# A change to a kernel

A Trainium2 kernel in raw Bass. Each change is traced through the code before it is run; then its result is given, and at the end why.

## The inputs

From the reference program:

~~~python
D_MODEL = 1024
BATCH = 1
SEQ = 1024
DEPTH = 1
DEC_BATCH = 1
DEC_SEQ = 32
PAST_LEN = 128
CHUNK = 64
Q_BLOCK = 128
RMS_EPS = 1e-6
NEG_INF = -1e30
MLA_HEADS = 8
QK_NOPE = 64
QK_ROPE = 32
QK_DIM = QK_NOPE + QK_ROPE
V_DIM = 64
Q_LORA = 256
KV_LORA = 128
ROPE_BASE = 10000.0
ATTN_SCALE = QK_DIM ** -0.5
RWKV_HEADS = 8
RWKV_HEAD = 64
RWKV_DIM = RWKV_HEADS * RWKV_HEAD
W_LORA = 64
A_LORA = 64
G_LORA = 128
LN_X_EPS = 64e-5
N_BRANCH = 2
BRANCH_DIM = 512
MLA_COLS = Q_LORA + KV_LORA + QK_ROPE
RWKV_COLS = 3 * RWKV_DIM + W_LORA + A_LORA + G_LORA
GATE_COLS = N_BRANCH * D_MODEL
IN_COLS = MLA_COLS + RWKV_COLS + GATE_COLS
N_GROUPS = 4
EXPERTS_PER_GROUP = 8
N_EXPERTS = N_GROUPS * EXPERTS_PER_GROUP
EXPERT_FF = 256
TOP_K = 2
MOE_BLOCK = 128
kernel_name = "hybrid_mla_rwkv7_hiermoe_stream_step"
~~~

The reference program's inputs, by name, type and shape:

~~~text
x_prompt: float32 [1, 1024, 1024]
x_sample: float32 [1, 32, 1024]
cache_kv_latent: float32 [1, 1, 128, 128]
cache_k_rope: float32 [1, 1, 128, 32]
state_wkv: float32 [1, 1, 8, 64, 64]
state_shift: float32 [1, 1, 1, 1792]
norm_mix_g: float32 [1, 1024]
w_in: float32 [1, 1024, 4256]
q_norm_g: float32 [1, 256]
w_uq: float32 [1, 256, 8, 96]
kv_norm_g: float32 [1, 128]
w_ukv: float32 [1, 128, 8, 128]
q_head_norm_g: float32 [1, 96]
k_head_norm_g: float32 [1, 96]
rwkv_mu: float32 [1, 1792]
rwkv_w0: float32 [1, 512]
rwkv_w2: float32 [1, 64, 512]
rwkv_a0: float32 [1, 512]
rwkv_a2: float32 [1, 64, 512]
rwkv_g2: float32 [1, 128, 512]
rwkv_k_k: float32 [1, 512]
rwkv_k_a: float32 [1, 512]
rwkv_r_k: float32 [1, 8, 64]
rwkv_lnx_g: float32 [1, 512]
rwkv_lnx_b: float32 [1, 512]
w_out: float32 [1, 2, 512, 1024]
norm_ffn_g: float32 [1, 1024]
w_router_group: float32 [1, 1024, 4]
b_router_group: float32 [1, 4]
w_router_expert: float32 [1, 1024, 4, 8]
b_router_expert: float32 [1, 4, 8]
w_expert_gate: float32 [1, 32, 1024, 256]
w_expert_up: float32 [1, 32, 1024, 256]
w_expert_down: float32 [1, 32, 256, 1024]
~~~

## The kernel

This version passes the check below. Parts that the changes do not touch are left out, as marked.

~~~python
import math
from contextlib import ExitStack
import concourse.bass as bass
from concourse import mybir
F32 = mybir.dt.float32
I32 = mybir.dt.int32
U32 = mybir.dt.uint32
ALU = mybir.AluOpType
ACT = mybir.ActivationFunctionType
AX = mybir.AxisListType.X
P = 128
D = 1024
DC = D // P
SEQ, DEC, PAST = 1024, 32, 128
NPT = SEQ // P
NT = NPT + 1
PAST_TILE = NT
EPS = 1e-6
H, NOPE, ROPE, VD = 8, 64, 32, 64
# ... lines 20 to 22 left out
MLA = QL + KL + ROPE
NEG = -1e30
HB = H // 2
RD, RH = 512, 64
ZC = 1792
ZT = ZC // P
W_LORA = 64
PAIRS = RD // P
# ... lines 31 to 41 left out
START = 1
class InOrder:
    def __init__(self, eng, sem):
        self.eng, self.sem, self.n = eng, sem, 0
# ... lines 46 to 52 left out
def at(x, t):
    s = x[bass.ds(t, 1)]
    names = "bcdef"[:len(s.shape) - 2]
    return s.rearrange("o a " + " ".join(names) + " -> (o a) " + " ".join(names))
# ... lines 57 to 78 left out
def inputs_stage(nc, io, early):
    HK = H * QK // 2
    with ExitStack() as c:
        sb = lambda n, s: c.enter_context(nc.sbuf_tensor("a_" + n, s, F32))
        sems = []
        def sem(n):
            sems.append(c.enter_context(nc.semaphore("a_" + n)))
            return sems[-1]
        banks = [c.enter_context(nc.psum_tensor(f"a_ps{i}", [P, 512], F32)) for i in range(8)]
# ... lines 88 to 102 left out
        hT = [sb(f"hT{j}", [P, DC, P]) for j in range(2)]
# ... lines 104 to 121 left out
        (w_in, first_in, past_in, consts_in, ones_set, dve_step,
         x_squared, r_ms, r_root, r_ready, spread_done, h_ready, z_done, z_copied, zm_ready, row_kept,
         p1_done, p1_copied, lat_ss, lat_ms, lat_root, c_ready, cT_done, cT_copied, qkv_done, qkv_copied, head_ms, head_root,
         qk_ready, qkT_done, qkT_copied, lat_stored, v_stored, qk_stored, zm_stored, shift_stored) = (sem(n) for n in (
# ... lines 126 to 129 left out
        x_in, xT_in, h_stored = ([sem(f"{n}{j}") for j in range(2)] for n in ("x_in", "xT_in", "h_stored"))
        wz_in = [sem(f"wz_in{n}") for n in range(4)]
# ... lines 132 to 141 left out
        def _(sp):
# ... lines 143 to 150 left out
            def store_h(t):
                sp.wait_ge(h_ready, t + 1)
                sp.dma_start(io["hT_d"][t], hT[t % 2][:]).then_inc(h_stored[t % 2], 16)
# ... lines 154 to 168 left out
            def load_for_mixing():
# ... lines 170 to 172 left out
                for dst, src in mixing_consts(early, io):
                    sp.dma_start(dst, src).then_inc(early["consts_in"], 16)
                sp.dma_start(early["zm"][0], io["zm_d"][0]).then_inc(early["zm_in0"], 16)
                sp.dma_start(early["hT"][0][:], io["hT_d"][0]).then_inc(early["hT_in0"], 16)
                sp.dma_start(early["wg"][0][:], io["w_gates"][:, :, 0:512]).then_inc(early["wg_in0"], 16)
# ... lines 178 to 184 left out
            for dst, src in ((wq[:], io["w_uq"]), (trigs[:], io["trig"].rearrange("t p n -> p t n")),
# ... lines 186 to 190 left out
                sp.dma_start(dst, src).then_inc(consts_in, 16)
# ... lines 192 to 230 left out
        def _(dve):
# ... lines 232 to 250 left out
            def shifted(t):
# ... lines 252 to 264 left out
                if t == NT - 1:
                    dve.tensor_copy(zlast[:, 1, :], zt[:, :, DEC]).then_inc(row_kept, 1)
# ... lines 267 to 319 left out
            dve.wait_ge(consts_in, 16 * 8)
# ... lines 321 to 336 left out
        def _(act):
# ... lines 338 to 343 left out
            def copy_p1(t):
                act.wait_ge(p1_done, t + 1)
                act.wait_ge(c_ready, turn(t))
                act.activation(p1[:], banks[P1_BANK][:, 0:MLA], ACT.Copy).then_inc(p1_copied, 1)
# ... lines 348 to 354 left out
            def copy_z(t, n):
# ... lines 356 to 359 left out
                act.activation(z[t % 2][:, g:g + k, 1:], banks[Z_BANKS[n % 2]][:, 0:k * P].rearrange("p (a b) -> p a b", a=k),
                               ACT.Copy).then_inc(z_copied, 1)
            def copy_cT(t):
                act.wait_ge(cT_done, turn(t) + 1)
                a = 2 if t == PAST_T else 0
                act.activation(cT[:, a:, :], banks[C_BANK][:, a * P:3 * P].rearrange("p (a b) -> p a b", b=P),
                               ACT.Copy).then_inc(cT_copied, 1)
# ... lines 367 to 383 left out
            def copy_turned(t):
# ... lines 385 to 387 left out
                for n, (b, h) in enumerate(turned_banks(t)):
                    act.wait_ge(qkT_done, turns_before(t) + n + 1)
                    act.activation(qkT[:, first + h:first + h + 4, :], banks[b][0:QK, :], ACT.Copy).then_inc(qkT_copied, 1)
# ... lines 391 to 490 left out
                turn_heads(t)
def mixing(nc, io, early):
# ... lines 493 to 499 stand in the diff
    there = lambda t: 0 <= t < NT
    with ExitStack() as c:
        sb = lambda n, s: c.enter_context(nc.sbuf_tensor("b_" + n, s, F32))
        sems = []
        def sem(n):
            sems.append(c.enter_context(nc.semaphore("b_" + n)))
            return sems[-1]
# ... lines 507 to 520 stand in the diff
        la = sb("la", [P, P])
        sg = sb("sg", [P, P])
        kk = sb("kk", [P, PAIRS, P])
        kn = sb("kn", [P, PAIRS, P])
# ... lines 525 to 536 left out
        rkk = kn
        tok = [sb(f"tok{j}", [P, 3, RD]) for j in range(2)]
        bon = [sb(f"bon{j}", [P, H]) for j in range(2)]
# ... lines 540 to 555 left out
        (set_done, lora_in, kk_sq, lora_done, gate_done, gate_copied, w_sum, w_sig, a_sum, a_sig, nn_ready, nn_root,
         cs_ready, e_ready, inverse_ready, feats_ready, v_turned, v_copied, rows_done, rows_copied, bon_done, bon_copied, wc_ready,
         gram_done, gram_copied, T_ready, U_ready, low_done, low_copied, merge_done, merged, x_done, x_copied, w_done, w_copied,
         y_done, y_copied, d_done, s_ready, var_ready, var_root, out_ready, ob_stored, state_out, state_stored,
         logits_done, logits_copied, bonus_ready, lower_copied, U_begun, no_logits, dve_step) = (sem(n) for n in (
             "set_done lora_in kk_sq lora_done gate_done gate_copied w_sum w_sig a_sum a_sig nn_ready nn_root "
             "cs_ready e_ready inverse_ready feats_ready v_turned v_copied rows_done rows_copied bon_done bon_copied wc_ready "
             "gram_done gram_copied T_ready U_ready low_done low_copied merge_done merged x_done x_copied w_done w_copied "
# ... lines 564 to 570 stand in the diff
        CONSTS = 11
        def after(eng, sem, n):
# ... lines 573 to 579 stand in the diff
        parts_upto = lambda q: (q // NT * NT - q // NT + q % NT) * DC + q // NT * 2
        fill_upto = lambda s: sum(fill_of(i, k) for i in range(-1, s + 1) for k in range(2 * NL))
        stores_upto = lambda q: 16 * sum(1 if tile_of(i) < LAST else len(QUADS) for i in range(q % 2, q, 2))
        def fill_of(s, k):
            return 3 if s < 0 else FILL_OF[k]
        @block.sync
        def _(sp):
            def load_hT(q):
# ... lines 588 to 596 stand in the diff
                sp.dma_start(zms[n % 2][:], io["zm_d"][n]).then_inc(zm_in[n % 2], 16)
            def store_logits(q):
                sp.wait_ge(logits_copied, q + 1)
                if tile_of(q) < LAST:
                    sp.dma_start(io["gate_d"][tile_of(q), :, unit_of(q), :], logits[q % 2][:]).then_inc(logits_stored[q % 2], 16)
                    return
                for n, rows in enumerate(QUADS):
                    sp.dma_start(io["gate_d"][LAST, 0:DEC, unit_of(q), n * FOLDED:(n + 1) * FOLDED],
                                 logits[q % 2][rows, 0:FOLDED]).then_inc(logits_stored[q % 2], 16)
            for n in range(2):
                sp.dma_start(io["gate_d"][LAST, DEC:, 2 * n:2 * n + 2, :], io["x"][LAST, DEC:, :].rearrange("p (a b) -> p a b", a=2)).then_inc(no_logits, 16)
# ... lines 608 to 613 stand in the diff
                    sp.wait_ge(out_ready, s - 1)
                    sp.dma_start(io["ob_d"][s - 2], y[:]).then_inc(ob_stored, 16)
                for _ in range(6):
                    if q < ITEMS and parts_upto(q + 1) <= fill_upto(s):
# ... lines 618 to 625 stand in the diff
                if s == LAST:
                    sp.wait_ge(bon_done, NT)
                    sp.wait_ge(v_turned, NT)
                    load_head(sp, io, early, 0, 0, early["head_in0"])
# ... lines 630 to 632 left out
            sp.dma_start(io["ob_d"][LAST], y[:]).then_inc(ob_stored, 16)
            sp.wait_ge(state_out, 2)
            sp.dma_start(io["wkv"][1], grown[:]).then_inc(state_stored, 16)
# ... lines 636 to 642 stand in the diff
            pool.memset(bias[:, 0:1], CENTRE)
            pool.memset(bias[:, 1:2], -CENTRE)
            pool.memset(one[:], 1.0)
# ... lines 646 to 648 left out
        def _(dve):
            step = InOrder(dve, dve_step)
            dve.wait_ge(consts_in, 16 * CONSTS)
            dve.wait_ge(set_done, 1)
            step(dve.tensor_tensor(ident64[:], ident[:, 0:HALF_T], ident[:, HALF_T:], ALU.add))
            col = lambda a, n: spread(a.unsqueeze(2), [P, n, P])
            r_of, k_of = lambda n: zms[n % 2][:, 0:PAIRS], lambda n: zms[n % 2][:, PAIRS:2 * PAIRS]
            heads = lambda a: spread(a.unsqueeze(2), [P, H, RH])
            def keys_squared(n):
                dve.wait_ge(zm_in[n % 2], 16 * (n // 2 + 1))
                after(dve, bon_done, n)
                step(dve.tensor_tensor(kk[:], k_of(n), col(k_k, PAIRS), ALU.mult))
                dve.tensor_tensor(kn[:], kk[:], kk[:], ALU.mult).then_inc(kk_sq, 1)
            def sums(n):
# ... lines 663 to 669 stand in the diff
                for p in range(PAIRS):
                    ins = dve.tensor_tensor_scan(cs[:, p, :], one[:], sig[:, p, :], 0.0, ALU.mult, ALU.add)
                step(ins)
# ... lines 673 to 685 left out
            def scaled_ar(n):
# ... lines 687 to 691 left out
                dve.tensor_tensor(rkk[:], rkk[:], col(r_k, PAIRS), ALU.mult).then_inc(feats_ready, 1)
# ... lines 693 to 735 left out
            def variance(t):
# ... lines 737 to 739 left out
                dve.tensor_scalar(st[:, 1], st[:, 1], 1.0 / RH, GN_EPS, ALU.mult, ALU.add).then_inc(var_ready, 1)
            def bonuses(t):
                dve.wait_ge(v_copied, t + 1)
                dve.wait_ge(bon_copied, t + 1)
# ... lines 744 to 819 left out
        def _(act):
            act.wait_ge(set_done, 1)
            def lora(n):
                act.wait_ge(zm_in[n % 2], 16 * (n // 2 + 1))
# ... lines 824 to 832 left out
            def key_root(n):
                act.wait_ge(nn_ready, n + 1)
                act.activation(kn[:], kn[:], ACT.Sqrt).then_inc(nn_root, 1)
            def decay(n):
# ... lines 837 to 841 left out
                rows = P if n < LAST else DEC
                act.activation(wc[n % 3][:], cs[:, :, rows - 1], ACT.Exp, scale=-KAPPA).then_inc(wc_ready, 1)
            def gate(n):
                act.wait_ge(gate_done, n + 1)
                after(act, out_ready, n - 2)
                act.activation(gs[n % 3][:], banks[C0][:], ACT.Copy).then_inc(gate_copied, 1)
            def values(n):
# ... lines 849 to 851 left out
                act.activation(tok[n % 2][:, 2, :], banks[XD][:], ACT.Copy).then_inc(v_copied, 1)
            def rows(n):
                act.wait_ge(rows_done, n + 1)
                after(act, d_done, n - 1)
                act.activation(tok[n % 2][:, 0, :], banks[C0][:], ACT.Copy)
                act.activation(tok[n % 2][:, 1, :], banks[C1][:], ACT.Copy).then_inc(rows_copied, 1)
# ... lines 858 to 864 stand in the diff
            def copy_w(t):
                act.wait_ge(w_done, t + 1)
                act.activation(W[:], banks[WY][:], ACT.Copy).then_inc(w_copied, 1)
            def copy_lower(t):
# ... lines 869 to 872 left out
                act.activation(U_right[HALF_T:, h:, :], U[t % 2][HALF_T:, 0:h, :], ACT.Copy).then_inc(lower_copied, 1)
            def copy_y(t):
                act.wait_ge(y_done, t + 1)
                after(act, ob_stored, 16 * t)
                act.activation(y[:], banks[WY][:].rearrange("p (h d) -> p h d", h=H), ACT.Copy).then_inc(y_copied, 1)
# ... lines 878 to 881 left out
            def copy_logits():
                q = done[0]
# ... lines 884 to 890 stand in the diff
                    copy_logits()
            issued = 0
# ... lines 893 to 925 left out
        def _(pe):
            pe.wait_ge(consts_in, 16 * CONSTS)
            pe.wait_ge(set_done, 1)
            filled = [0, 0]
            def fill(count):
                for _ in range(count):
                    q, part = filled
                    if q == ITEMS:
                        return
                    u = unit_of(q)
# ... lines 936 to 949 stand in the diff
                        mm.then_inc(logits_done, 1)
            def lora(n):
                pe.wait_ge(lora_in, n + 1)
                after(pe, gram_copied, PAIRS * n)
                for p in range(PAIRS):
                    cols = slice(p * P, (p + 1) * P)
                    pe.matmul(banks[C0][:, cols], wa2[0:W_LORA, cols], la[0:W_LORA, :], start=True, stop=True)
# ... lines 957 to 970 stand in the diff
            def rows(n):
                pe.wait_ge(inverse_ready, n + 1)
                pe.wait_ge(gate_copied, n + 1)
                pe.wait_ge(a_sum, n + 1)
                for p in range(PAIRS):
                    cols = slice(p * P, (p + 1) * P)
                    pe.transpose(banks[C0][:, cols], kt[:, p, :], ident[:])
                    mm = pe.transpose(banks[C1][:, cols], bt[:, p, :], ident[:])
# ... lines 979 to 987 stand in the diff
                    pe.wait_ge(feats_ready, n + 1)
                    pe.wait_ge(rows_copied, n + 1)
                else:
                    pe.wait_ge(gram_copied, PAIRS * n + p)
                for j in range(2):
                    bank = banks[(C0, C1)[j]]
                    f = slice(RH * j, RH * j + RH)
                    pe.matmul(bank[:, 0:2 * P], bt[f, p, :], art[n % 2][f, p, :], start=True, stop=True)
                    mm = pe.matmul(bank[:, 2 * P:], kt[f, p, :], art[n % 2][f, p, :], start=True, stop=True)
                mm.then_inc(gram_done, 1)
# ... lines 998 to 1003 stand in the diff
                    for h in (2 * p, 2 * p + 1):
                        cols = slice(h * RH, (h + 1) * RH)
                        for q in HALVES:
                            mm = pe.matmul(banks[XD][q, cols], M[t % 2][:, h, 1, 0:P][:, q], tok[t % 2][:, 2, cols],
                                           start=False, stop=(h % 2 == 1))
                mm.then_inc(x_done, 1)
            def solved(t):
                pe.wait_ge(x_copied, t + 1)
# ... lines 1012 to 1017 left out
                if t < LAST:
                    pe.wait_ge(lower_copied, t + 1)
                    for h in range(H):
                        cols = slice(h * RH, (h + 1) * RH)
                        mm = pe.matmul(banks[WY][HALF_T:, cols], U_right[:, h, :], X[:, cols], start=True, stop=True)
                mm.then_inc(w_done, 1)
            def state(t):
# ... lines 1025 to 1030 stand in the diff
                        pe.matmul(banks[XD][q, cols], tok[t % 2][0:real, 1, cols], W[0:real, cols], start=True, stop=False)
                    for q, cols in heads:
                        mm = pe.matmul(banks[XD][q, cols], tok[t % 2][0:real, 0, cols], tok[t % 2][0:real, 2, cols],
# ... lines 1034 to 1113 left out
def load_head(sp, io, early, h, j, sem):
    head = lambda x: x[:, :, bass.ds(h, 1), :]
    sp.dma_start(early["qT"][j], head(io["qT_d"][0:NT]).rearrange("t d o n -> d t (o n)")).then_inc(sem, 16)
    sp.dma_start(early["kT"][j], head(io["kT_d"]).rearrange("t d o n -> d t (o n)")).then_inc(sem, 16)
    sp.dma_start(early["v"][j], head(io["v_d"]).rearrange("t p o n -> p t (o n)")).then_inc(sem, 16)
def attention(nc, io, keep, early):
    STEPS = NT
    with ExitStack() as c:
        sb = lambda n, s: c.enter_context(nc.sbuf_tensor("c_" + n, s, F32))
        sems = []
        def sem(n):
            sems.append(c.enter_context(nc.semaphore("c_" + n)))
            return sems[-1]
        ps = lambda n, s: c.enter_context(nc.psum_tensor("c_" + n, s, F32))
# ... lines 1128 to 1133 stand in the diff
        probs = [sb(f"probs{i}", [P, NPT * P]) for i in range(2)]
        probsT = sb("probsT", [P, NPT, P])
        top = sb("top", [P, 2])
# ... lines 1137 to 1139 left out
        (const_in, score_done, score_free, top_ready, exp_done, turn_done, turn_dve, turn_act, probs_free, pv_done, acc_copied,
         total_free, dve_step) = (sem(n) for n in (
             "const_in score_done score_free top_ready exp_done turn_done turn_dve turn_act probs_free pv_done acc_copied "
             "total_free dve_step").split())
# ... lines 1144 to 1149 stand in the diff
        keys = [[(k, P) for k in range(i + 1)] for i in range(NPT)] + [[(PAST_TILE, P), (NPT, DEC)]]
        width = [sum(n for _, n in ks) for ks in keys]
        ROUND = 2 * STEPS
        ROUNDS = H // 2
        head_of = lambda p: p // STEPS % 2
        TILE_ORDER = (NPT - 1, 0, NPT - 2, 1, NPT - 3, 2, NPT - 4, NPT, 3)
        tile_of = lambda p: TILE_ORDER[p % STEPS]
# ... lines 1157 to 1163 left out
        def _(sp):
            def load(u, j):
                load_head(sp, io, early, u * 2 + j, j, head_in[j])
            def body(u, ahead):
                for j in range(2):
                    part = bass.ds(u * 2 + j, 1)
                    sp.dma_start(keep["wo"][:, part, :], io["w_out"][:, part, :]).then_inc(keep["branch_weights_in"], 16)
                    sp.wait_ge(acc_copied, ROUND * u + STEPS * (j + 1) + START)
                    sp.dma_start(io["oa_d"][:, :, bass.ds(u * 2 + j, 1), :].rearrange("t p o n -> p t (o n)"),
# ... lines 1173 to 1180 stand in the diff
                             (begun["places"][:], io["places"].partition_broadcast(P)), (begun["nobody"][:], io["nobody"])):
                sp.dma_start(dst, src).then_inc(keep["begun_in"]["consts"], 16)
            sp.dma_start(begun["gate0"][:], io["gate_d"][0]).then_inc(keep["begun_in"]["gate"], 16)
# ... lines 1184 to 1191 stand in the diff
            def maximum(u, p):
                b, s = p % 2, tile_of(p)
                sc = score[b][:].rearrange("p a n -> p (a n)")
                dve.wait_ge(score_done, ROUND * u + p + 1 + START)
                if s < NPT:
                    step(dve.memset(sc[0:64, width[s] - 64:width[s]], NEG))
                dve.tensor_reduce(top[:, b:b + 1], sc[:, 0:width[s]], AX, ALU.max, negate=True).then_inc(top_ready, 1)
            def body(u, ahead):
                step.lap()
                for p in range(ROUND):
# ... lines 1202 to 1208 left out
                    else:
                        step(dve.tensor_copy(probsT[:, 0, :], turned[0][:, 0:P]))
                        dve.tensor_copy(probsT[0:DEC, 1, :], turned[0][0:DEC, P:2 * P]).then_inc(turn_dve, 1)
# ... lines 1212 to 1225 left out
        def _(act):
# ... lines 1227 to 1239 left out
            def body(u, ahead):
                for p in range(ROUND):
                    if p + 1 < ROUND + ahead:
                        exponential(u, p + 1)
                    n = len(keys[tile_of(p)])
                    G = ROUND * u + p
                    if n > 4:
# ... lines 1247 to 1252 stand in the diff
        def _(pe):
            pe.wait_ge(const_in, 16 + START)
            def scores(u, p):
                b, s, j = p % 2, tile_of(p), head_of(p)
                if p % STEPS == 0:
# ... lines 1258 to 1268 left out
            def body(u, ahead):
                for p in range(ROUND):
# ... lines 1271 to 1277 left out
                    for n, (_, m) in enumerate(keys[s]):
                        mm = pe.transpose(turned[n // 4][0:m, n % 4 * P:(n % 4 + 1) * P], probs[b][:, n * P:n * P + m], ident[:])
                        if n == 3 and wide:
                            mm.then_inc(turn_done, 1)
# ... lines 1282 to 1287 stand in the diff
                    pe.sem_inc(probs_free, 1)
                    pe.wait_ge(acc_copied, G + START)
                    for n, (k, m) in enumerate(keys[s]):
# ... lines 1291 to 1299 stand in the diff
        sb = lambda n, s, d=F32: c.enter_context(nc.sbuf_tensor("d_" + n, s, d))
        sems = []
        def sem(n):
            sems.append(c.enter_context(nc.semaphore("d_" + n)))
            return sems[-1]
        banks = [c.enter_context(nc.psum_tensor(f"d_ps{i}", [P, 512], F32)) for i in range(8)]
        wo, begun = keep["wo"], keep["begun"]
        wr, br, ident, before, g_ffn, count_up, real, token, places, nobody = (begun[n] for n in "wr br ident before g_ffn count_up real token places nobody".split())
        ones = sb("ones", [P, P])
        gate = [begun["gate0"]] + [sb(f"gate{j}", [P, UNITS, 512]) for j in range(1, 2)]
# ... lines 1310 to 1336 left out
        (set_done, oT_done, oT_copied, sig_done, proj_done, mixed_done, x_done, x_sq,
         ms_ready, rms_root, h2_ready, h2T_done, h2T_copied, lg_done, lg_copied, neg_top, g_sum, d_ready, d_sig, both_ready,
         count_done, counted, told_ready, table_done, rows_known, index_set, index_seen, dve_step) = (sem(n) for n in (
# ... lines 1340 to 1342 left out
        logits_in, o_in, h2_stored = ([sem(f"{n}{j}") for j in range(2)] for n in ("logits_in", "o_in", "h2_stored"))
        x_in, x_stored = ([sem(f"{n}{j}") for j in range(3)] for n in ("x_in", "x_stored"))
        consts_in, logits_in[0], x_in[0], o_in[0] = (keep["begun_in"][n] for n in ("consts", "gate", "x", "o"))
# ... lines 1346 to 1350 left out
        def after(eng, sem, n):
            if n > 0:
                eng.wait_ge(sem, n)
        @block.sync
        def _(sp):
# ... lines 1356 to 1361 left out
            def load_logits(t):
                after(sp, x_done, t - 1)
                sp.dma_start(gate[t % 2][:], io["gate_d"][t]).then_inc(logits_in[t % 2], 16)
# ... lines 1365 to 1379 left out
            for t in range(NT):
                if 1 <= t <= WB_EARLY:
                    e = t - 1
                    sp.dma_start(keep["wgu"][e][:], io["w_gate_up"][ORDER[e]]).then_inc(keep["weights_in"][f"up_in{e}"], 16)
                    sp.dma_start(keep["wd"][e][:], io["w_down"][ORDER[e]]).then_inc(keep["weights_in"][f"down_in{e}"], 16)
# ... lines 1385 to 1397 left out
        def _(pool):
# ... lines 1399 to 1407 left out
            for e in range(EARLY):
# ... lines 1409 to 1411 left out
                pool.indirect_dma_start(xg[e][:], None, io["h2_d"].rearrange("t p n -> (t p) n"),
                                        bass.IndirectOffsetOnAxis(ap=index[e][:, 0:1], axis=0),
                                        bounds_check=NT * P - 1, oob_is_err=False).then_inc(keep["gathered"][f"x_in{e}"], 16)
        @block.vector
        def _(dve):
# ... lines 1417 to 1421 left out
            def unit(t, u):
# ... lines 1423 to 1426 left out
                dve.wait_ge(proj_done, UNITS * t + u + 1)
                dve.tensor_tensor(m[:], gate[t % 2][:, u, :], banks[2 + u][:], ALU.mult).then_inc(mixed_done, 1)
                dve.wait_ge(mixed_done, UNITS * t + u + 1)
# ... lines 1430 to 1434 left out
            def norm(n):
                col = ms[:, n:n + 1]
                dve.wait_ge(x_sq, n + 1)
                dve.tensor_scalar(col, col, 1.0 / D, EPS, ALU.mult, ALU.add).then_inc(ms_ready, 1)
# ... lines 1439 to 1442 left out
                dve.scalar_tensor_tensor(h2[n % 2][:], x[n % 3][:], col, g_ffn[:], ALU.mult, ALU.mult).then_inc(h2_ready, 1)
# ... lines 1444 to 1500 left out
            dve.wait_ge(consts_in, 16 * CONSTS)
# ... lines 1502 to 1525 left out
        def _(act):
            def copy_oT(t):
                act.wait_ge(oT_done, t + 1)
                after(act, proj_done, UNITS * (t - 1))
                act.activation(oT[t % 2][:, 0:HB, :], banks[0][:].rearrange("p (a b) -> p a b", b=P), ACT.Copy).then_inc(oT_copied, 1)
            def sigmoid(t):
                act.wait_ge(logits_in[t % 2], 16 * (t // 2 + 1))
                act.activation(gate[t % 2][:], gate[t % 2][:], ACT.Sigmoid).then_inc(sig_done, 1)
# ... lines 1534 to 1538 left out
            def copy_h2T(n):
                act.wait_ge(h2T_done, n + 1)
                act.activation(h2T[:, 0:4, :], banks[6][:].rearrange("p (a b) -> p a b", b=P), ACT.Copy).then_inc(h2T_copied, 1)
# ... lines 1542 to 1564 left out
        def _(pe):
            pe.wait_ge(consts_in, 16 * CONSTS)
            pe.wait_ge(keep["branch_weights_in"], 16 * H)
# ... lines 1568 to 1628 left out
def experts(nc, io, keep):
# ... lines 1630 to 1634 left out
    with ExitStack() as c:
        sb = lambda n, s, d=F32: c.enter_context(nc.sbuf_tensor("f_" + n, s, d))
        sems = []
        def sem(n):
            sems.append(c.enter_context(nc.semaphore("f_" + n)))
            return sems[-1]
        ps = lambda n: c.enter_context(nc.psum_tensor("f_" + n, [P, 512], F32))
# ... lines 1642 to 1680 left out
        ident_in, const_in, table_set, entries_ready, slot_in, one_set, plan_ready, dve_step = (sem(n) for n in (
            "ident_in const_in table_set entries_ready slot_in one_set plan_ready dve_step").split())
        s = {n: sem(n) for n in names}
        o = {n: sem("o_" + n) for n in names + ["up_in0", "down_in0", "weight_set", "y_seen", "add_seen"]}
# ... lines 1685 to 1760 left out
        def _(sp):
            def work(n):
                e = sp.value_load(plan[0:1, bass.ds(n, 1)], min_val=0, max_val=NE - 1)
                sp.wait_ge(o["down_done"], n + START)
                sp.dma_start(wgu[0][:], at(io["w_gate_up"], e)).then_inc(o["up_in0"], 16)
                sp.dma_start(wd[0][:], at(io["w_down"], e)).then_inc(o["down_in0"], 16)
# ... lines 1767 to 1787 left out
        def _(pool):
# ... lines 1789 to 1806 left out
            def work(n):
                pool.wait_ge(o["turn_done"], n + START)
                pool.tensor_copy(oindex[:], slot[:, bass.ds(n, 1), 0]).then_inc(o["index_set"], 1)
# ... lines 1810 to 1841 left out
        def _(dve):
            step = InOrder(dve, dve_step)
            def work(n):
                dve.wait_ge(o["y_dve"], n + START)
                dve.wait_ge(o["y_act"], n + START)
                dve.tensor_copy(weight[:], slot[:, bass.ds(n, 1), 1]).then_inc(o["weight_set"], 1)
# ... lines 1848 to 1913 left out
        def _(act):
            copy = lambda dst, src: act.activation(dst, src, ACT.Copy)
            def work(n):
# ... lines 1917 to 1921 left out
                act.activation(y[0][:, 0:512], down[0][0:CAP, :], ACT.Copy, scale=weight[:, 0:1]).then_inc(o["y_act"], 1)
            copy_turned(act, copy, s, 0, 0, None, 0, "turn_act")
            copy_turned(act, copy, s, 1, 1, None, 0, "turn_act")
            for e in range(NE):
# ... lines 1926 to 1930 left out
                act.activation(y[e % 2][:, 0:512], down[0][0:CAP, :], ACT.Copy, scale=weights[:, ORDER[e]:ORDER[e] + 1]).then_inc(s["y_act"], 1)
# ... lines 1932 to 1949 left out
def layer(nc, io):
    with ExitStack() as c:
        sb = lambda n, s, d=F32: c.enter_context(nc.sbuf_tensor(n, s, d))
        gathered = {n: c.enter_context(nc.semaphore(n)) for n in (
            "scattered", "x_in0", "x_in1", "x_in2", "x_in3", "o_x_in0", "added0", "added1", "o_added")}
        branch_weights_in = c.enter_context(nc.semaphore("branch_weights_in"))
        upto_attention = c.enter_context(ExitStack())
        upto_mixing = c.enter_context(ExitStack())
        right = lambda s, n, shape: s.enter_context(nc.sbuf_tensor("r_" + n, shape, F32, side="right"))
        zm = right(upto_attention, "zm", [P, 2, ZT * P])
        flat = zm[:].rearrange("p a b -> p (a b)")
        view = lambda rows, a, k: flat[0:rows, a:a + k[0] * k[1]].rearrange("p (x y) -> p x y", y=k[1])
        early = dict(
# ... lines 1963 to 1974 stand in the diff
        upto_mixing.close()
        keep = dict(
            run=sb("run", [P, NE]),
# ... lines 1978 to 1984 left out
            weights_in={f"{w}_in{j}": c.enter_context(nc.semaphore(f"{w}_in{j}")) for w in ("up", "down") for j in range(WB)},
# ... lines 1986 to 1988 left out
        with ExitStack() as upto_merge:
            keep["wo"] = upto_merge.enter_context(nc.sbuf_tensor("wo", [P, 2 * HB, D], F32))
            keep["begun"] = {n: upto_merge.enter_context(nc.sbuf_tensor("m_" + n, [P] + s, F32)) for n, s in (
                ("wr", [DC, RT]), ("br", [RT]), ("ident", [P]), ("before", [P]), ("g_ffn", [D]), ("count_up", [NE]), ("real", [1]), ("token", [NT]), ("places", [CAP]), ("nobody", [NE]),
                ("gate0", [4, 512]), ("x0", [D]), ("o0", [2, H * VD]))}
            keep["begun_in"] = {n: upto_merge.enter_context(nc.semaphore("m_" + n)) for n in ("consts", "gate", "x", "o")}
# ... lines 1995 to 1998 left out
def lay_out(inputs):
# ... lines 2000 to 2028 left out
    return dict(
# ... lines 2030 to 2040 left out
        same_head=(f // RH == r // RH).astype(np.float32),
# ... lines 2042 to 2044 left out
        w_gates=chunks(np.ascontiguousarray(w_in[:, MLA + ZC:])), w_out=chunks(i["w_out"][0].reshape(2 * RD, D)),
# ... lines 2046 to 2060 left out
def kernel(**inputs):
# ... lines 2062 to 2066 left out
    io = {n: nc.dram_tensor(n, a.shape, mybir.dt.from_np(a.dtype), kind="ExternalInput").ap() for n, a in arrays.items()}
    for n, s in OUTPUTS.items():
        io[n] = nc.dram_tensor(n, s, F32, kind="ExternalOutput").ap()
    for n, s in SCRATCH.items():
        io[n] = nc.dram_tensor(n, s, F32, kind="Internal").ap()
# ... lines 2072 to 2074 left out
    rows = {n: np.asarray(got[n])[0:NT].reshape(NT * P, -1) for n in ("out", "lat", "kpe")}
# ... lines 2076 to 2085 left out
~~~

## The check

Each version is built for the chip and then run in the instruction-level simulator with its race detector on. The run must end, and the outputs must be finite and agree with the reference within bounds. A version can fail by a data race, a semaphore race, a deadlock, NaN or inf, wrong values, a read of memory that it has not written, or a refusal by the build. The simulator fills memory that was never written with NaN and refuses most reads of bytes that still belong to an earlier tile.

## Change 1, to the kernel above

~~~diff
--- before.py
+++ after.py
@@ -493,7 +493,7 @@
     LEVELS = (2, 4, 8, 16, 32, 64)
     NL = len(LEVELS)
     TURNED = sum(2 * w <= 32 for w in LEVELS)
-    UNITS, UW = 4, 512
+    UNITS, UW = 3, 512
     ITEMS = UNITS * NT
     LAST = NT - 1
     levels_of = lambda t: NL if t < LAST else sum(w < DEC for w in LEVELS)
@@ -507,14 +507,15 @@
         solve = c.enter_context(nc.psum_tensor("b_solve", [P, 2, 512], F32))
         banks = {i: c.enter_context(nc.psum_tensor(f"b_ps{i}", [P, 512], F32)) for i in range(2, 8)}
         paired = lambda i: banks[i][:].rearrange("p (a b) -> p a b", a=PAIRS)
-        NORMS, XD, WY, C0, C1, FILL = range(2, 8)
+        XD, WY, C0, C1 = range(2, 6)
+        FILLS = (6, 7)
         HALVES = (slice(0, P // 2), slice(P // 2, P))
         HALF_T, Q = P // 2, P // 4
         slot_of = lambda h, g: h if g == 0 else (h + H // 2) % H
         wa2, g2, ident, vecs, ln, same_head, causal, first, merge_mask, state_given = (early["consts"][n] for n in (
             "wa2 g2 ident vecs ln same_head causal first merge_mask state_given").split())
         w0, a0, k_k, k_a, r_k = (vecs[:, ZT + PAIRS * n:ZT + PAIRS * (n + 1)] for n in range(5))
-        wg = [early["wg"][0], sb("wg1", [P, DC, UW])]
+        wg = [early["wg"][0], sb("wg1", [P, DC, UW]), sb("wg2", [P, DC, UW])]
         hT = [early["hT"][0], sb("hT1", [P, DC, P])]
         logits = [sb(f"logits{j}", [P, UW]) for j in range(2)]
         zms = early["zm"]
@@ -564,7 +565,8 @@
              "y_done y_copied d_done s_ready var_ready var_root out_ready ob_stored state_out state_stored "
              "logits_done logits_copied bonus_ready lower_copied U_begun no_logits dve_step").split())
         logits_stored = [sem("logits_stored0"), sem("logits_stored1")]
-        zm_in, hT_in, wg_in = ([early[f"{n}0"], sem(f"{n}1")] for n in ("zm_in", "hT_in", "wg_in"))
+        zm_in, hT_in = ([early[f"{n}0"], sem(f"{n}1")] for n in ("zm_in", "hT_in"))
+        wg_in = [early["wg_in0"], sem("wg_in1"), sem("wg_in2")]
         consts_in = early["consts_in"]
         c.callback(give_back, nc, sems)
         block = c.enter_context(nc.Block())
@@ -573,7 +575,7 @@
             if n > 0:
                 eng.wait_ge(sem, n)
         unit_of, tile_of = lambda q: q // NT, lambda q: q % NT
-        FILL_OF = (2, 2, 3, 2, 3, 2, 3, 4, 2, 1, 2, 2)
+        FILL_OF = (1, 1, 2, 2, 2, 2, 2, 3, 1, 1, 1, 2)
         QUADS = [slice(DEC * n, DEC * n + DEC) for n in range(P // DEC)]
         FOLDED = UW // len(QUADS)
         parts_of = lambda q: DC if tile_of(q) < LAST else 2
@@ -588,9 +590,12 @@
                 after(sp, logits_done, q - 1)
                 sp.dma_start(hT[q % 2][:], io["hT_d"][tile_of(q)]).then_inc(hT_in[q % 2], 16)
             def load_wg(u):
-                after(sp, logits_done, (u - 1) * NT)
                 col = u % 2 * D + u // 2 * UW
-                sp.dma_start(wg[u % 2][:], io["w_gates"][:, :, col:col + UW]).then_inc(wg_in[u % 2], 16)
+                if u == UNITS:
+                    sp.wait_ge(logits_done, NT)
+                    sp.dma_start(wg[0][:], io["w_gates"][:, :, col:col + UW]).then_inc(early["wg_last_in"], 16)
+                    return
+                sp.dma_start(wg[u][:], io["w_gates"][:, :, col:col + UW]).then_inc(wg_in[u], 16)
             def load_zm(n):
                 after(sp, bon_done, n - 1)
                 after(sp, v_turned, n - 1)
@@ -608,6 +613,7 @@
             load_hT(1)
             load_zm(1)
             load_wg(1)
+            load_wg(2)
             q = 0
             for s in range(-1, NT + 1):
                 if s >= 2:
@@ -618,8 +624,8 @@
                         store_logits(q)
                         if q + 2 < ITEMS:
                             load_hT(q + 2)
-                        if tile_of(q) == LAST and unit_of(q) + 2 < UNITS:
-                            load_wg(unit_of(q) + 2)
+                        if q == NT:
+                            load_wg(UNITS)
                         q += 1
                 if s + 3 < NT:
                     load_zm(s + 3)
@@ -636,7 +642,7 @@
             sp.wait_ge(state_stored, 32)
             sp.wait_ge(ob_stored, 16 * NT)
             for j in range(2):
-                sp.wait_ge(logits_stored[j], stores_upto(ITEMS + j))
+                sp.wait_ge(logits_stored[j], stores_upto(ITEMS + (ITEMS + j) % 2))
             sp.wait_ge(no_logits, 32)
         @block.gpsimd
         def _(pool):
@@ -663,7 +669,7 @@
                 dve.wait_ge(lora_done, n + 1)
                 dve.tensor_tensor(sig[:], paired(C0), col(w0, PAIRS), ALU.add).then_inc(w_sum, 1)
                 dve.tensor_tensor(av[:], paired(C1), col(a0, PAIRS), ALU.add).then_inc(a_sum, 1)
-                dve.tensor_scalar(kn[:], paired(NORMS), 1e-24, None, ALU.max).then_inc(nn_ready, 1)
+                dve.tensor_scalar(kn[:], paired(XD), 1e-24, None, ALU.max).then_inc(nn_ready, 1)
             def decays(n):
                 dve.wait_ge(w_sig, n + 1)
                 after(dve, wc_ready, n)
@@ -858,7 +864,7 @@
             def bonus_factors(n):
                 act.wait_ge(bon_done, n + 1)
                 after(act, bonus_ready, n - 1)
-                act.activation(bon[n % 2][:], banks[NORMS][:, 0:H], ACT.Copy).then_inc(bon_copied, 1)
+                act.activation(bon[n % 2][:], banks[XD][:, 0:H], ACT.Copy).then_inc(bon_copied, 1)
             def copy_x(t):
                 act.wait_ge(x_done, t + 1)
                 act.activation(X[:], banks[XD][:], ACT.Copy).then_inc(x_copied, 1)
@@ -884,7 +890,7 @@
                 act.wait_ge(logits_done, q + 1)
                 after(act, logits_stored[q % 2], stores_upto(q))
                 n = UW if tile_of(q) < LAST else FOLDED
-                act.activation(logits[q % 2][:, 0:n], banks[FILL][:, 0:n], ACT.Copy).then_inc(logits_copied, 1)
+                act.activation(logits[q % 2][:, 0:n], banks[FILLS[q % 2]][:, 0:n], ACT.Copy).then_inc(logits_copied, 1)
                 done[0] += 1
             def copy_logits_upto(matmuls):
                 while done[0] < ITEMS and parts_upto(done[0] + 1) <= matmuls:
@@ -936,14 +942,14 @@
                     if part == 0:
                         pe.wait_ge(hT_in[q % 2], 16 * (q // 2 + 1))
                         if tile_of(q) == 0:
-                            pe.wait_ge(wg_in[u % 2], 16 * (u // 2 + 1))
-                        after(pe, logits_copied, q)
+                            pe.wait_ge(wg_in[u], 16)
+                        after(pe, logits_copied, q - 1)
                     for k in range(DC * part // parts_of(q), DC * (part + 1) // parts_of(q)):
                         if tile_of(q) < LAST:
-                            mm = pe.matmul(banks[FILL][:], hT[q % 2][:, k, :], wg[u % 2][:, k, :], start=(k == 0), stop=(k == DC - 1))
+                            mm = pe.matmul(banks[FILLS[q % 2]][:], hT[q % 2][:, k, :], wg[u][:, k, :], start=(k == 0), stop=(k == DC - 1))
                             continue
                         for n, rows in enumerate(QUADS):
-                            mm = pe.matmul(banks[FILL][rows, 0:FOLDED], hT[q % 2][:, k, 0:DEC], wg[u % 2][:, k, n * FOLDED:(n + 1) * FOLDED],
+                            mm = pe.matmul(banks[FILLS[q % 2]][rows, 0:FOLDED], hT[q % 2][:, k, 0:DEC], wg[u][:, k, n * FOLDED:(n + 1) * FOLDED],
                                            start=(k == 0), stop=(k == DC - 1), tile_position=(0, DEC * n))
                     filled[:] = (q, part + 1) if part + 1 < parts_of(q) else (q + 1, 0)
                     if filled[1] == 0:
@@ -957,14 +963,16 @@
                     pe.matmul(banks[C1][:, cols], wa2[W_LORA:, cols], zms[n % 2][W_LORA:, 12, :], start=True, stop=True)
                 pe.wait_ge(kk_sq, n + 1)
                 after(pe, bon_copied, n)
+                after(pe, x_copied, n - 1)
                 for p in range(PAIRS):
-                    mm = pe.matmul(banks[NORMS][:, p * P:(p + 1) * P], same_head[:], kn[:, p, :], start=True, stop=True)
+                    mm = pe.matmul(banks[XD][:, p * P:(p + 1) * P], same_head[:], kn[:, p, :], start=True, stop=True)
                 mm.then_inc(lora_done, 1)
             def gate(n):
                 pe.wait_ge(w_sum, n + 1)
                 pe.matmul(banks[C0][:], sg[:], g2[:], start=True, stop=True).then_inc(gate_done, 1)
             def values(n):
                 after(pe, s_ready, n - 1)
+                pe.wait_ge(nn_ready, n + 1)
                 for p in range(PAIRS):
                     mm = pe.transpose(banks[XD][:, p * P:(p + 1) * P], zms[n % 2][:, 2 * PAIRS + p, :], ident[:])
                 mm.then_inc(v_turned, 1)
@@ -979,9 +987,9 @@
                 mm.then_inc(rows_done, 1)
             def bonus_factors(n):
                 pe.wait_ge(feats_ready, n + 1)
-                pe.wait_ge(nn_ready, n + 1)
+                pe.wait_ge(v_copied, n + 1)
                 for p in range(PAIRS):
-                    mm = pe.matmul(banks[NORMS][:, 2 * p:2 * p + 2], rkk[:, p, :], same_head[:, 0:P:RH], start=True, stop=True)
+                    mm = pe.matmul(banks[XD][:, 2 * p:2 * p + 2], rkk[:, p, :], same_head[:, 0:P:RH], start=True, stop=True)
                 mm.then_inc(bon_done, 1)
             def products(n, p):
                 if p == 0:
@@ -998,6 +1006,7 @@
             def right_side(t):
                 after(pe, s_ready, t)
                 pe.wait_ge(v_copied, min(t + 2, NT))
+                pe.wait_ge(bon_copied, min(t + 2, NT))
                 for p in range(PAIRS):
                     for q in HALVES:
                         pe.matmul(banks[XD][q, p * P:(p + 1) * P], art[t % 2][:, p, 0:P][:, q], S[t % 2][:, p, :], start=True, stop=False)
@@ -1025,6 +1034,7 @@
                 real = P if t < LAST else DEC
                 pe.wait_ge(w_copied, t + 1)
                 pe.wait_ge(rows_copied, t + 1)
+                pe.wait_ge(nn_ready, min(t + 3, NT))
                 for p in range(PAIRS):
                     heads = [(q, slice((2 * p + j) * RH, (2 * p + j + 1) * RH)) for j, q in enumerate(HALVES)]
                     for q, cols in heads:
@@ -1128,6 +1138,13 @@
         score = [ps(f"score{i}", [P, 2, 512]) for i in range(2)]
         turned = [ps(f"turned{i}", [P, 512]) for i in range(2)]
         acc = ps("acc", [P, 512])
+        fill = ps("fill", [P, 512])
+        UNIT, UW = 3, 512
+        QUADS = [slice(DEC * n, DEC * n + DEC) for n in range(P // DEC)]
+        FOLDED = UW // len(QUADS)
+        hT = [sb(f"hT{j}", [P, DC, P]) for j in range(2)]
+        logits = sb("logits", [P, UW])
+        wg = early["wg"][0]
         ident = sb("ident", [P, P])
         qT, kT, v = early["qT"], early["kT"], early["v"]
         qT[1], kT[1], v[1] = sb("qT1", [QK, NT, P])[:], sb("kT1", [QK, NT + 1, P])[:], sb("v1", [P, NT + 1, VD])[:]
@@ -1144,6 +1161,8 @@
         head_in = [early["head_in0"], sem("head_in1")]
         HEAD_START = (0, START)
         out_stored = [sem("out_stored0"), sem("out_stored1")]
+        fill_done, fill_copied = sem("fill_done"), sem("fill_copied")
+        hT_in, logits_stored = ([sem(f"{n}{j}") for j in range(2)] for n in ("hT_in", "logits_stored"))
         begun = keep["begun"]
         prime(nc, [s for s in sems if not s.name.endswith("_step")] + list(keep["weights_in"].values()))
         block = c.enter_context(nc.Block())
@@ -1173,8 +1192,19 @@
                                  out[j][:]).then_inc(out_stored[j], 16)
                     if ahead:
                         load(u + 1, j)
+                    sp.wait_ge(fill_copied, u * 2 + j + 1 + START)
+                    sp.dma_start(io["gate_d"][bass.ds(u * 2 + j, 1), :, UNIT:, :].rearrange("o p a n -> (o p) (a n)"),
+                                 logits[:]).then_inc(logits_stored[j], 16)
+                    if ahead:
+                        load_hT(u * 2 + 2 + j, j)
+                    elif j == 0:
+                        load_hT(NPT, 0)
+            def load_hT(n, j):
+                sp.dma_start(hT[j][:], at(io["hT_d"], n)).then_inc(hT_in[j], 16)
             sp.dma_start(ident[:], io["ident"]).then_inc(const_in, 16)
+            load_hT(0, 0)
             load(0, 1)
+            load_hT(1, 1)
             for dst, src in ((begun["ident"][:], io["ident"]), (begun["wr"][:], io["w_router"]), (begun["br"][:], io["b_router"].partition_broadcast(P)),
                              (begun["before"][:], io["causal"][:, 0:P]), (begun["g_ffn"][:], io["norm_ffn_g"].partition_broadcast(P)),
                              (begun["count_up"][:], io["count_up"].partition_broadcast(P)), (begun["real"][:], io["real"]), (begun["token"][:], io["token"]),
@@ -1184,8 +1214,12 @@
             sp.dma_start(begun["x0"][:], io["x"][0]).then_inc(keep["begun_in"]["x"], 16)
             sp.dma_start(begun["o0"][:, 1, :], io["ob_d"][0].rearrange("p h d -> p (h d)")).then_inc(keep["begun_in"]["o"], 16)
             rounds(sp, body)
+            sp.wait_ge(fill_copied, NT + START)
+            for n, rows in enumerate(QUADS):
+                sp.dma_start(io["gate_d"][NPT, 0:DEC, UNIT, n * FOLDED:(n + 1) * FOLDED], logits[rows, 0:FOLDED]).then_inc(logits_stored[0], 16)
             for j in range(2):
                 sp.wait_ge(out_stored[j], 16 * ROUNDS + START)
+                sp.wait_ge(logits_stored[j], 16 * (ROUNDS + len(QUADS) * (1 - j)) + START)
         @block.vector
         def _(dve):
             step = InOrder(dve, dve_step)
@@ -1247,6 +1281,15 @@
                         act.wait_ge(turn_done, 2 * G + 2 + START)
                         act.wait_ge(pv_done, G + START)
                         act.activation(probsT[:, 4:n, :], turned[1][:, 0:(n - 4) * P], ACT.Copy).then_inc(turn_act, 1)
+                    if p % STEPS == STEPS - 1:
+                        j = head_of(p)
+                        act.wait_ge(fill_done, u * 2 + j + 1 + START)
+                        act.wait_ge(logits_stored[1 - j], 16 * (u + j) + START)
+                        act.activation(logits[:], fill[:], ACT.Copy).then_inc(fill_copied, 1)
+                if not ahead:
+                    act.wait_ge(fill_done, NT + START)
+                    act.wait_ge(logits_stored[1], 16 * ROUNDS + START)
+                    act.activation(logits[:, 0:FOLDED], fill[:, 0:FOLDED], ACT.Copy).then_inc(fill_copied, 1)
             exponential(0, 0)
             rounds(act, body)
         @block.tensor
@@ -1282,6 +1325,7 @@
                     mm.then_inc(turn_done, 1 if wide else 2)
                     if p + 2 < ROUND + ahead:
                         scores(u, p + 2)
+                    gate_part(u, j, p % STEPS)
                     pe.wait_ge(turn_dve, G + 1 + START)
                     if wide:
                         pe.wait_ge(turn_act, wide_before(u, p) + 1 + START)
@@ -1291,9 +1335,28 @@
                         for q in (slice(0, P // 2), slice(P // 2, P)):
                             mm = pe.matmul(acc[q, 0:VD], probsT[0:m, n, q], v[j][0:m, k, :], start=(n == 0), stop=(n == len(keys[s]) - 1))
                     mm.then_inc(pv_done, 1)
+            def gate_part(u, j, k):
+                if k == DC:
+                    return
+                if k == 0:
+                    pe.wait_ge(hT_in[j], 16 * u + 16 + START)
+                    pe.wait_ge(fill_copied, u * 2 + j + START)
+                mm = pe.matmul(fill[:], hT[j][:, k, :], wg[:, k, :], start=(k == 0), stop=(k == DC - 1))
+                if k == DC - 1:
+                    mm.then_inc(fill_done, 1)
+            def last_gates():
+                pe.wait_ge(hT_in[0], 16 * (ROUNDS + 1) + START)
+                pe.wait_ge(fill_copied, NPT + START)
+                for k in range(DC):
+                    for n, rows in enumerate(QUADS):
+                        mm = pe.matmul(fill[rows, 0:FOLDED], hT[0][:, k, 0:DEC], wg[:, k, n * FOLDED:(n + 1) * FOLDED],
+                                       start=(k == 0), stop=(k == DC - 1), tile_position=(0, DEC * n))
+                mm.then_inc(fill_done, 1)
+            pe.wait_ge(early["wg_last_in"], 16)
             scores(0, 0)
             scores(0, 1)
             rounds(pe, body)
+            last_gates()
 def merge(nc, io, keep):
     UNITS = 4
     with ExitStack() as c:
@@ -1963,12 +2026,12 @@
             zm=[zm[:, j].rearrange("p (a b) -> p a b", b=P) for j in range(2)],
             qT=[view(QK, 0, (NT, P)), None], kT=[view(QK, NT * P, (NT + 1, P)), None],
             v=[view(P, (2 * NT + 1) * P, (NT + 1, VD)), None],
-            wg=[right(upto_mixing, "wg0", [P, DC, 512])],
+            wg=[right(upto_attention, "wg0", [P, DC, 512])],
             hT=[right(upto_mixing, "hT0", [P, DC, P])],
             consts={n: right(upto_mixing, n, [P] + s) for n, s in (
                 ("wa2", [RD]), ("g2", [RD]), ("ident", [P]), ("vecs", [ZT + 5 * PAIRS]), ("ln", [2, RD]), ("same_head", [P]),
                 ("causal", [2 * P]), ("first", [2, P]), ("merge_mask", [5, P // 4]), ("state_given", [PAIRS, P]))},
-            **{n: c.enter_context(nc.semaphore("r_" + n)) for n in ("consts_in", "zm_in0", "hT_in0", "wg_in0", "head_in0")},
+            **{n: c.enter_context(nc.semaphore("r_" + n)) for n in ("consts_in", "zm_in0", "hT_in0", "wg_in0", "head_in0", "wg_last_in")},
         )
         inputs_stage(nc, io, early)
         mixing(nc, io, early)
~~~

### Trace

1. The diff, in order.
- Mixing: `UNITS` 4 to 3 (ITEMS 36 to 27). The NORMS bank goes; XD, WY, C0, C1 are banks 2 to 5 and FILLS are 6 and 7.
- `wg` has three buffers and `wg_in` three semaphores; `FILL_OF` is smaller.
- `load_wg`: unit 3 goes into wg[0] with `wg_last_in`; the final `logits_stored` wait changes.
- Norms and bonus factors move into XD, with new waits on `x_copied`, `nn_ready`, `v_copied` and `bon_copied`.
- Attention: PSUM `fill`, SBUF `hT` and `logits`, five semaphores. SP stores unit 3 to `gate_d`, ACT copies it, PE computes it in `gate_part` and `last_gates`.
- Layer: wg0 lives to the end of attention; `wg_last_in` is added.

2. Do the fill counts cover the work? `parts_upto(27)` = (27-3)*8+6 = 198. `FILL_OF` sums to 20, and s=-1 gives 12*3 = 36, so `fill_upto(8)` = 36+180 = 216. At s=-1, 36 parts allow four items (32), below the six trips of the SP loop. The counts cover all 27 items.

3. Final store waits: j=0 gives `stores_upto(28)`, items 0 to 26 even; j=1 gives `stores_upto(27)`, items 1 to 25 odd. Both parities are right.

4. Fill banks: item q uses bank 6+q%2 and `after(pe, logits_copied, q - 1)` requires item q-2 to be copied. That protects the reused bank.

5. Weights: columns for u=0..3 are 0, 1024, 512, 1536. Unit 3 overwrites wg[0] after `sp.wait_ge(logits_done, NT)`, so items 0 to 8 have finished reading it. PE in attention does `pe.wait_ge(early["wg_last_in"], 16)`. wg0 sits on `upto_attention`, below the `upto_mixing` tensors, so closing the latter leaves it.

6. Is XD safe with its new users? `lora(n)` waits `bon_copied` n and `x_copied` n-1; `values(n)` waits `nn_ready` n+1 and `s_ready` n-1; `bonus_factors(n)` waits `v_copied` n+1; `right_side(t)` waits `bon_copied` t+2; `state(t)` waits `nn_ready` t+3. For t=0 this reads: right_side(0), X copied, lora(2), norms read, state(0), then values(2) after `s_ready` 1. Each writer waits for the preceding reader. It deadlocks if PE issues `lora(2)` outside the window between right_side(0) and state(0); the lines that issue it are left out.

7. PSUM in attention: score 4 banks, turned 2, acc 1, fill 1, eight in all. The `fill` group owns its bank, so its start flag clears no other group. In `last_gates` each of four outputs owns one 32-partition quadrant, and by the Trainium skill's PSUM page a first matmul clears only bank × quadrants it writes.

8. SBUF: attention gains 16 KiB (wg0), 8 KiB (hT) and 2 KiB (logits); mixing gains 16 KiB. The totals depend on left-out allocations and cannot be formed.

9. Semaphores of the new pipeline, primed to 1. First trip u=0, j=0: PE waits `hT_in[0]` 17, met by `load_hT(0, 0)`, and `fill_copied` 1, met by the prime. k=7 raises `fill_done` to 2; ACT at p=8 waits for 2. Middle, u=2, j=1: tile 5, `hT_in[1]` 49 after three loads; ACT waits `logits_stored[0]` 16*3+1 for tile 4. Last: `hT_in[0]` reaches 81 = 16*5+1, `fill_copied` 9 before `last_gates`, then 10 for SP. Final store counts are 16*8+1 and 16*4+1. All agree.

10. Deadlock among these? SP waits `fill_copied` after `acc_copied` of the same head; ACT's wait at p=8 depends on PE's p=7, and at p=17 on the store SP issues after p=8. No cycle appears.

11. Reuse of single buffers: `load_hT` into hT[j] follows `fill_copied`, which follows PE's reads; the logits rewrite follows the prior store. Closed.

12. Who reads `gate_d` unit 3, and when? Merge reads later tiles with `load_logits`, after attention. But tile 0 is prefetched inside attention by an unchanged line: `sp.dma_start(begun["gate0"][:], io["gate_d"][0])`. `gate0` is `[4, 512]`, so it reads all four units. It stands before `rounds(sp, body)`.

13. Was unit 3 of tile 0 written by then? Mixing now stores only units 0 to 2 of tiles 0 to 7. The `no_logits` DMAs cover only rows from DEC of tile LAST. The one writer of `gate_d[0, :, 3, :]` is the new store in `body` at u=0, j=0, after `sp.wait_ge(fill_copied, 0 + 0 + 1 + START)`, so it is issued after the prefetch. The scratch bytes read were never written: 128 rows of 512 values.

14. Is the prefetch ordered against that store? The prefetch increments `keep["begun_in"]["gate"]`. SP's printed waits before the store are `acc_copied` and `fill_copied`; neither follows from the prefetch. Sharing the SP queue is not enough: the Trainium skill's DMA page says DMAs on one queue are not ordered across the 16 engines, and only the completion semaphore orders them. So a DRAM read and a DRAM write of the same bytes stand unordered, on every run.

15. Could merge repair the values? `logits_in[0]` for t=0 is this same prefetch semaphore. Merge would apply Sigmoid to `gate[0]` and multiply unit 3 with NaN bytes. If nothing stopped the run earlier, NaN would reach the output.

16. Ranking. The certain fault is the prefetch of tile 0's gates. The DMA only copies never-written bytes, which the simulator holds as NaN; the race shows when the first head's store writes them, well before merge's Sigmoid. A rejection of the copy itself as an unwritten read is the main alternative, then NaN. SBUF space is a smaller, unresolved risk. The forecast is a data race on `gate_d[0]` unit 3.

Verdict before the run: it fails with a data race (chance of passing: 4 in 100).

### Result

The version produced NaN or inf.

~~~text
NonfiniteError: gate_d has 65536 nan elements, 25%
~~~

## Trying a fix

Steps 12 and 13 found this fault. The 65536 NaN elements are 128 rows of 512 columns, one unit of tile 0, and 25% is that unit among the four that the `gate0` prefetch reads from `gate_d`. The prefetch has to follow the completed store of unit 3.

~~~diff
--- before.py
+++ after.py
@@ -1211,5 +1211,4 @@
                              (begun["places"][:], io["places"].partition_broadcast(P)), (begun["nobody"][:], io["nobody"])):
                 sp.dma_start(dst, src).then_inc(keep["begun_in"]["consts"], 16)
-            sp.dma_start(begun["gate0"][:], io["gate_d"][0]).then_inc(keep["begun_in"]["gate"], 16)
             sp.dma_start(begun["x0"][:], io["x"][0]).then_inc(keep["begun_in"]["x"], 16)
             sp.dma_start(begun["o0"][:, 1, :], io["ob_d"][0].rearrange("p h d -> p (h d)")).then_inc(keep["begun_in"]["o"], 16)
@@ -1221,4 +1220,5 @@
                 sp.wait_ge(out_stored[j], 16 * ROUNDS + START)
                 sp.wait_ge(logits_stored[j], 16 * (ROUNDS + len(QUADS) * (1 - j)) + START)
+            sp.dma_start(begun["gate0"][:], io["gate_d"][0]).then_inc(keep["begun_in"]["gate"], 16)
         @block.vector
         def _(dve):
~~~

The moved DMA follows SP's waits for the full counts 129 and 65 of `logits_stored`, so every unit of tile 0 has landed and the read is ordered after the write. Its semaphore is still raised once by 16 and still outlives attention, so merge's wait stays right. No space is added. The remaining risk is a second fault that the NaN hid, in attention's new semaphores or in left-out lines of merge; the printed counts agree, so a pass is likely. Chance of passing: 87 in 100.

The patched version passed the check.

The pass confirms that the moved prefetch reads written data and that the counts in the tail do not deadlock; the patched version was not run on a chip. The patch cures the fault, but it waits for more than tile 0: the prefetch now follows the stores of all tiles, so its overlap with the head rounds is given up. Directly after `rounds(sp, body)`, behind a wait on `logits_stored[0]` for `16 * ROUNDS + START`, would be an earlier place.

## Why change 1 failed

A read of DRAM scratch has to follow the completion of every writer of its bytes; the Trainium skill's DMA page lets no shared queue stand in for the wait on the completion semaphore. Before the change mixing stored all four units and waited for `logits_stored` before it ended, which protected the unchanged prefetch.

The fault would be met on a chip too: the code has the prefetch read bytes that the step has not produced, and merge takes them as logits (not run).

The trace in hindsight. Steps 12 and 13 reached the cause, down to "128 rows of 512 values". Step 16 went wrong in ranking: "The DMA only copies never-written bytes, which the simulator holds as NaN; the race shows when the first head's store writes them". It assumed without checking that a DMA read of NaN passes quietly and that the later store would be reported first. The order in the printed code pointed the other way: the prefetch precedes `rounds(sp, body)`, while the conflicting store needs `fill_copied` from the first head.

Step 15 holds as the conditional it is. The message names `gate_d`, the source, so the run stopped before merge could spread the NaN. Step 1 miscounts: attention gains six semaphores, not five (`fill_done`, `fill_copied`, two `hT_in` and two `logits_stored`); nothing later rests on that count.

Step 14 claims too much with "only the completion semaphore orders them" and "unordered, on every run". Within one ring, that is one queue of one DMA engine, a later packet's write does come after an earlier packet's read. The later store and the prefetch are unordered only where their packets for the same bytes run on different engines. No run reported such a pair. The patched version does not depend on this: its prefetch waits for the full counts of both `logits_stored` semaphores.

To carry over. When a change moves the writing of part of a DRAM scratch tensor to a later stage, find each unchanged prefetch of that tensor and check that it waits for the new writer's completion semaphore. When such a read comes before any write, weigh NaN at the read above a race with the later store.
